# A change to a kernel

A Trainium2 kernel in raw Bass. Each change is traced through the code before it is run; then its result is given, and at the end why.

## The inputs

From the reference program:

~~~python
D_MODEL = 1024
BATCH = 1
SEQ = 1024
DEPTH = 2
PLE_DIM = 256
MIX_WIDTH = D_MODEL
N_EVEN = (DEPTH + 1) // 2
N_ODD = DEPTH // 2
DEEPNORM_ALPHA = (2.0 * DEPTH) ** 0.25
DEEPNORM_BETA = (8.0 * DEPTH) ** -0.25
LN_EPS = 1e-5
RMS_EPS = 1e-6
DN_HEADS = 4
DN_DK = 128
DN_DV = 128
DN_WIDTH = DN_HEADS * DN_DV
DN_QKV = 2 * DN_HEADS * DN_DK + DN_WIDTH
DN_AB = 4 * DN_HEADS
DN_CONV = 5
DN_CHUNK = 64
RK_HEADS = 8
RK_HEAD = 64
RK_WIDTH = RK_HEADS * RK_HEAD
RK_DECAY_LORA = 64
RK_ICLR_LORA = 64
RK_SHIFT = 3 * RK_WIDTH + 2 * RK_DECAY_LORA + RK_ICLR_LORA
RK_GN_EPS = 64e-5
EVEN_SPLITS = [DN_QKV, DN_QKV + DN_AB, DN_QKV + DN_AB + DN_WIDTH, DN_QKV + DN_AB + DN_WIDTH + RK_SHIFT]
EVEN_IN = DN_QKV + DN_AB + DN_WIDTH + RK_SHIFT + RK_WIDTH
RK_SPLITS = [RK_WIDTH, 2 * RK_WIDTH, 3 * RK_WIDTH, 3 * RK_WIDTH + RK_DECAY_LORA, 3 * RK_WIDTH + 2 * RK_DECAY_LORA]
HY_WIDTH = MIX_WIDTH
HY_ORDER = 2
HY_SHORT = 3
HY_EMB = 33
HY_FILTER_WIDTH = 64
HY_TARGET = 1e-2
def setup_inputs(seed=0):
    out = dict(first_inputs(seed))
    for name, value in second_inputs(seed + 1).items():
        if name != "x":
            out[name + "_2"] = value
    return out
def setup_inputs(seed=0):
    import zlib
    import numpy as np
    out = dict(_drawn_inputs(seed))
    spreads = {}
    factors = {'dn_norm': 8.0,
     'rk_w2': 8.0,
     'rk_a0': 8.0,
     'rk_a2': 2.967,
     'rk_k_k': 8.0,
     'rk_k_a': 8.0,
     'rk_r_k': 4.063,
     'rk_ln_w': 8.0,
     'rk_ln_b': 8.0,
     'hy_conv_b': 8.0,
     'hy_ffn_w1': 5.451,
     'hy_ffn_b1': 8.0,
     'hy_ffn_w2': 5.875,
     'hy_ffn_b2': 8.0,
     'hy_ffn_w3': 5.767,
     'hy_ffn_b3': 8.0,
     'hy_ffn_freq': 8.0,
     'hy_ffn_out': 5.511,
     'hy_deltas': 8.0,
     'ple_norm': 4.399,
     'ada_b_2': 3.422,
     'norm1_gain_2': 8.0,
     'mla_q_a_gain_2': 8.0,
     'mla_w_q_b_2': 3.943,
     'mla_kv_a_gain_2': 8.0,
     'mla_q_gain_2': 8.0,
     'mla_k_gain_2': 8.0,
     'nsa_q_gain_2': 8.0,
     'nsa_kc_gain_2': 8.0,
     'nsa_ks_gain_2': 8.0,
     'nsa_kw_gain_2': 8.0,
     'cmp_pos_k_2': 8.0,
     'cmp_w1_k_2': 5.369,
     'cmp_w2_k_2': 5.106,
     'cmp_pos_v_2': 8.0,
     'norm2_gain_2': 8.0}
    for name, (base, spread) in spreads.items():
        noise = np.random.default_rng([zlib.crc32(name.encode()), seed]).standard_normal(out[name].shape)
        drawn = base * np.exp(spread * noise) if base else spread * noise
        out[name] = jnp.asarray(drawn.astype(out[name].dtype))
    for name, factor in factors.items():
        out[name] = (out[name] * factor).astype(out[name].dtype)
    return out
~~~

## The kernel

This version passes the check below. Parts that the changes do not touch are left out, as marked.

~~~python
from contextlib import ExitStack
import numpy as np
import concourse.bass as bass
from concourse import mybir
F32 = mybir.dt.float32
I32 = mybir.dt.int32
F32R = mybir.dt.float32r
BF16 = mybir.dt.bfloat16
ALU = mybir.AluOpType
ACT = mybir.ActivationFunctionType
AX = mybir.AxisListType
ds = bass.ds
# ... lines 13 to 105 left out
class Weights:
    def __init__(self, st, kt, wt, split):
        self.kt, self.wt, self.split = kt, wt, split
        self.raw = st.sb("w", [P, 2, kt, P])
        if split:
            self.hi, self.lo = st.sb("w_hi", [P, 2, kt, P]), st.sb("w_lo", [P, 2, kt, P])
# ... lines 112 to 288 left out
def linear(nc, tag, srcs, kt, wt, nt, dst, kind="copy", side=(), side_row=(0, 0), col=None, width=T,
# ... lines 290 to 293 left out
    with Stage(nc, tag) as st:
# ... lines 295 to 298 left out
        else:
            xs = [st.sb(f"x{n}", [P, kt, width]) for n in range(len(srcs))]
        if split_here:
            his, los = ([st.sb(f"{part}{n}", [P, kt, width]) for n in range(len(srcs))] for part in ("x_hi", "x_lo"))
# ... lines 303 to 306 left out
        weights = Weights(st, kt, wt, split)
# ... lines 308 to 315 left out
        src_in, col_in = [st.sem(f"src_in{k}") for k in range(0 if kept_in else kt)], st.sem("col_in")
# ... lines 317 to 332 left out
        with nc.Block(no_gpsimd_drain=True) as block:
# ... lines 334 to 351 left out
            def _(pe):
                def turn_(i):
                    for u in range(2):
# ... lines 355 to 357 left out
                        for k in range(kt):
# ... lines 359 to 362 left out
                            for h in range(halves):
                                part = slice(h * H2, (h + 1) * H2)
                                pairs = weights.pairs(u, k, hi[:, k, part] if split else None, x[:, k, part])
                                for n, (a, b) in enumerate(pairs):
                                    mm = pe.matmul(ps[:, u, h, :], a, b, start=(k == 0 and n == 0),
                                                   stop=(k == kt - 1 and n == len(pairs) - 1))
                                if k == kt - 1:
# ... lines 370 to 374 left out
            def _(dve):
# ... lines 376 to 379 left out
                if split_here:
                    for k in range(kt):
# ... lines 382 to 471 left out
def norm(nc, tag, src, kt, dst, scale, bias, eps, average, centre=False, gains=None):
    with Stage(nc, tag) as st:
        kept_in, kept_out = isinstance(src, Kept), isinstance(dst, Kept)
        parts_out = kept_out and dst.is_split
        y = dst.t if kept_out and not parts_out else st.sb("y", [P, kt, T])
# ... lines 477 to 481 left out
        if gains is not None:
            gain_t = st.sb("gain", [P, 2, kt])
# ... lines 484 to 489 left out
        x_in = [st.sem(f"x_in{k}") for k in range(0 if kept_in else kt)]
# ... lines 491 to 494 left out
        with nc.Block(no_gpsimd_drain=True) as block:
            @block.sync
            def _(sp):
# ... lines 498 to 502 left out
                if not kept_out:
                    for k in range(kt):
                        sp.wait_ge(out_ready, k + 1)
                        sp.dma_start(rows(dst, k * P), y[:, k, :]).then_inc(stored, 16)
                    sp.wait_ge(stored, 16 * kt)
            @block.tensor
            def _(pe):
                pe.wait_ge(const_in, 16 * consts)
                if centre:
                    for k in range(kt):
                        if x_in:
                            pe.wait_ge(x_in[k], 16)
                        for h in range(2):
                            mm = pe.matmul(pm[:, h, :], avg[:, :], x[:, k, h * H2:(h + 1) * H2],
                                           start=(k == 0), stop=(k == kt - 1))
                    mm.then_inc(mean_done, 1)
                for k in range(kt):
                    pe.wait_ge(squared, k + 1)
                    for h in range(2):
                        mm = pe.matmul(pv[:, h, :], avg[:, :], sq[:, k % 2, h * H2:(h + 1) * H2],
                                       start=(k == 0), stop=(k == kt - 1))
                    mm.then_inc(sq_used, 1)
            @block.scalar
            def _(act):
                for k in range(kt):
# ... lines 528 to 537 left out
                for k in range(kt):
# ... lines 539 to 542 left out
            def _(dve):
                if centre:
                    dve.wait_ge(mean_done, 1)
                    for k in range(kt):
                        dve.tensor_tensor(y[:, k, :], x[:, k, :], flat(pm), ALU.subtract).then_inc(centred, 1)
                dve.wait_ge(sq_used, kt)
# ... lines 549 to 552 left out
                if centre:
                    dve.wait_ge(centred, kt)
                for k in range(kt):
# ... lines 556 to 558 left out
                if parts_out:
                    for k in range(kt):
# ... lines 561 to 564 left out
def linear_conv(nc, tag, x, wt, nt, taps, w, dst, bias=False, silu=False, l2=None, shift=False,
# ... lines 566 to 568 left out
    turns = nt // 2
    with Stage(nc, tag) as st:
# ... lines 571 to 589 left out
        ready, per = (out_ready, 1) if l2 else ((silu_done, 1) if silu else (tap, taps))
# ... lines 591 to 594 left out
        def loop(eng, body):
            body(0)
            if turns > 2:
                with eng.Fori(1, turns - 1) as i:
                    body(i)
            body(turns - 1)
        extra = beside(st) if beside else Beside()
        with nc.Block(no_gpsimd_drain=True) as block:
            @block.sync
            def _(sp):
# ... lines 605 to 609 left out
                with sp.Fori(0, turns) as i:
# ... lines 611 to 615 left out
            def _(pe):
# ... lines 617 to 644 left out
                if l2:
                    squares(1, turns)
                extra.tensor_last(pe)
            @block.scalar
            def _(act):
# ... lines 650 to 678 left out
                if l2:
                    roots(1, turns)
            @block.vector
            def _(dve):
# ... lines 683 to 698 left out
                def convolve(i, u):
# ... lines 700 to 714 left out
                    if not (isinstance(i, int) and i == turns - 1):
# ... lines 716 to 735 left out
                if l2:
                    lengths(1, turns, nt - 1, 16 * (turns - 1))
                extra.vector_last(dve)
            @block.gpsimd
            def _(pool):
                with pool.Fori(0, turns) as i:
# ... lines 742 to 745 left out
                for u in range(2):
                    pool.wait_ge(stored[u], 16 * turns)
# ... lines 748 to 751 left out
def delta_net(nc, tag, qkv, ab, a_log, dt_bias, consts, dst):
    NCH = T // P
    LV = 6
    XN = 2 * LV + 1
    NH = 4
    with Stage(nc, tag) as st:
# ... lines 758 to 765 left out
        first = [st.ps(f"first{d}", [P, NH, P]) for d in range(2)]
        second = [st.ps(f"second{d}", [P, NH, P]) for d in range(2)]
# ... lines 768 to 773 left out
        per = [{n: st.sem(f"{n}{d}") for n in names} for d in range(2)]
        bufs = [{n: st.sb(f"{n}{d}", [P, NH, P]) for n in ("eg", "dt", "kb", "rest", "vn", "vt", "s", "sd", "o")} for d in range(2)]
        turns = [[{n: st.sb(f"{n}{d}{u}", [P, NH, P]) for n in ("ktok", "vb", "kbd", "qd", "pt", "xtf")}
# ... lines 777 to 793 left out
        with nc.Block(no_gpsimd_drain=True) as block_:
# ... lines 795 to 809 left out
            def _(pool):
                for d in range(2):
                    pool.memset(bufs[d]["s"][:, :, :], 0.0).then_inc(zeroed, 1)
                    for u in range(2):
                        pool.memset(turns[d][u]["xtf"][:, :, :], 0.0).then_inc(zeroed, 1)
                pool.wait_ge(const_in, 144)
                pool.wait_ge(zeroed, 6)
                for i in range(-1, NCH + 1):
                    k, c = i - 1, i + 1
                    for d in range(2):
                        s, b = per[d], bufs[d]
# ... lines 821 to 827 left out
                    for d in range(2):
                        s, b, t = per[d], bufs[d], turns[d][c % 2]
# ... lines 830 to 837 left out
                    for n, (lo, hi) in enumerate(((0, 3), (3, LV))):
# ... lines 839 to 846 left out
                        if n == 0:
                            for d in range(2):
                                s, b, t = per[d], bufs[d], turns[d][c % 2]
# ... lines 850 to 858 left out
            def _(dve):
# ... lines 860 to 874 left out
                def sums(d, c):
                    s, b = per[d], bufs[d]
# ... lines 877 to 884 left out
                def scaled_keys(d, c):
                    s, b = per[d], bufs[d]
# ... lines 887 to 891 left out
                    dve.tensor_tensor(b["kb"][:, :, :], keys(d, c), second[d][:, :, :], ALU.mult).then_inc(s["kb"], 1)
                def triangle(d, c):
                    s, b = per[d], bufs[d]
# ... lines 895 to 900 left out
                def corner(d, c):
                    s, b = per[d], bufs[d]
# ... lines 903 to 913 left out
                def next_x(d, i, l):
# ... lines 915 to 927 left out
                    for e in (1 - d, d):
                        dve.tensor_tensor(turns[d][i % 2]["xtf"][block(e), :, block(e)], xt[d][block(e), :, :],
                                          joined[d][block(e), 0, :, :], ALU.add).then_inc(s["x_ready"], 1)
                def rest(d, k):
                    s, b = per[d], bufs[d]
                    dve.wait_ge(s["read"], k + 1)
                    dve.wait_ge(s["v_scaled"], k + 1)
                    dve.tensor_tensor(b["rest"][:, :, :], turns[d][k % 2]["vb"][:, :, :], second[d][:, :, :],
                                      ALU.subtract).then_inc(s["rest"], 1)
                def tail(d, k):
                    s, b = per[d], bufs[d]
                    dve.wait_ge(s["v_new"], k + 1)
                    dve.wait_ge(s["ends"], 2 * k + 2)
                    dve.tensor_tensor(b["vt"][:, :, :], second[d][:, :, :], bl4(ends[d][k % 2][:, 1, :]),
                                      ALU.mult).then_inc(s["v_tail"], 1)
                def weights_qk(d, c):
                    s, b = per[d], bufs[d]
# ... lines 945 to 947 left out
                    dve.tensor_tensor(turns[d][c % 2]["pt"][:, :, :], first[d][:, :, :], b["dt"][:, :, :], ALU.mult).then_inc(s["pt"], 1)
                def values(d, c):
                    s = per[d]
                    dve.wait_ge(s["v_turned"], c + 1)
                    dve.tensor_tensor(turns[d][c % 2]["vb"][:, :, :], first[d][:, :, :], bl4(beta_of(d, c)),
                                      ALU.mult).then_inc(s["v_scaled"], 1)
                def new_state(d, k):
                    s, b = per[d], bufs[d]
                    dve.wait_ge(s["state_add"], k + 1)
                    dve.wait_ge(s["s_faded"], k + 1)
                    dve.tensor_tensor(b["s"][:, :, :], b["sd"][:, :, :], second[d][:, :, :], ALU.add).then_inc(s["s_ready"], 1)
# ... lines 959 to 1005 left out
            def _(act):
# ... lines 1007 to 1013 left out
                def row_decay(d, c):
                    s, b = per[d], bufs[d]
# ... lines 1016 to 1020 left out
                def pair_decay(d, c):
                    s, b = per[d], bufs[d]
# ... lines 1023 to 1030 left out
                def join(d, i):
# ... lines 1032 to 1035 left out
                    act.activation(turns[d][i % 2]["xtf"][early[d], :, late[d]], joined[d][early[d], 0, :, :],
                                   ACT.Copy).then_inc(s["joint"], 1)
                def copy_new(d, k):
                    s, b = per[d], bufs[d]
                    act.wait_ge(s["v_tail"], k + 1)
                    act.activation(b["vn"][:, :, :], second[d][:, :, :], ACT.Copy).then_inc(s["v_copied"], 1)
                def copy_keys(d, c):
# ... lines 1043 to 1046 left out
                    act.activation(turns[d][c % 2]["ktok"][:, :, :], second[d][:, :, :], ACT.Copy).then_inc(s["k_copied"], 1)
                def store(d, k):
                    s, b = per[d], bufs[d]
# ... lines 1050 to 1052 left out
                    act.activation(b["o"][:, :, :], second[d][:, :, :], ACT.Copy).then_inc(s["o_copied"], 1)
# ... lines 1054 to 1093 left out
            def _(pe):
# ... lines 1095 to 1113 left out
                def sums(d, c):
# ... lines 1115 to 1125 left out
                    for h in range(NH):
                        mm = pe.matmul(second[d][:, h, :], beta_of(d, c)[:, h:h + 1].to_broadcast([P, P]), ident[:, :],
                                       start=True, stop=True)
                    mm.then_inc(s["beta"], 1)
                def key_products(d, c):
# ... lines 1131 to 1134 left out
                    for h in range(NH):
                        mm = pe.matmul(first[d][:, h, :], keys(d, c)[:, h, :], bufs[d]["kb"][:, h, :], start=True, stop=True)
# ... lines 1137 to 1151 left out
                def turn_keys(d, c):
# ... lines 1153 to 1156 left out
                    for h in range(NH):
                        mm = pe.transpose(second[d][:, h, :], keys(d, c)[:, h, :], ident[:, :])
# ... lines 1159 to 1175 left out
                def level_z(d, i, l):
# ... lines 1177 to 1184 left out
                    else:
                        for h in range(NH):
                            mm = pe.matmul(joined[d][early[d], 0, h, :], ys[d][late[d], h, :],
                                           turns[d][i % 2]["xtf"][late[d], h, late[d]], start=True, stop=True)
                    mm.then_inc(s["z_done"], 1)
                def read_state(d, k):
                    s, b = per[d], bufs[d]
# ... lines 1192 to 1195 left out
                    for h in range(NH):
                        mm = pe.matmul(second[d][:, h, :], turns[d][k % 2]["kbd"][:, h, :], b["s"][:, h, :], start=True, stop=True)
                    mm.then_inc(s["read"], 1)
                def solve(d, k):
                    s, b = per[d], bufs[d]
# ... lines 1201 to 1203 left out
                    for h in range(NH):
                        mm = pe.matmul(second[d][:, h, :], turns[d][k % 2]["xtf"][:, h, :], b["rest"][:, h, :], start=True, stop=True)
                    mm.then_inc(s["v_new"], 1)
                def outputs(d, k):
                    s, b, t = per[d], bufs[d], turns[d][k % 2]
                    pe.wait_ge(s["v_copied"], k + 1)
                    pe.wait_ge(s["v_tail"], k + 1)
                    pe.wait_ge(s["pt"], k + 1)
                    pe.wait_ge(s["qd"], k + 1)
                    for h in range(NH):
                        pe.matmul(second[d][:, h, :], b["s"][:, h, :], t["qd"][:, h, :], start=True, stop=False)
                        mm = pe.matmul(second[d][:, h, :], b["vn"][:, h, :], t["pt"][:, h, :], start=False, stop=True)
                    mm.then_inc(s["out"], 1)
                def add_state(d, k):
                    s, b, t = per[d], bufs[d], turns[d][k % 2]
# ... lines 1219 to 1221 left out
                    for h in range(NH):
                        mm = pe.matmul(second[d][:, h, :], t["ktok"][:, h, :], b["vt"][:, h, :], start=True, stop=True)
                    mm.then_inc(s["state_add"], 1)
                for i in range(-1, NCH + 1):
# ... lines 1226 to 1261 left out
                    if behind:
                        for d in both:
                            outputs(d, k)
# ... lines 1265 to 1289 left out
RH = 64
RPAIRS = 4
RCH = T // RH
def front(nc, tag, x, fill, wt, a, c, qkv, s_rk, gates, decayed, shared, last_decay):
# ... lines 1294 to 1318 left out
    with Stage(nc, tag) as st:
# ... lines 1320 to 1327 left out
        cw = st.sb("cols", [P, RPAIRS, 5])
# ... lines 1329 to 1700 left out
                    dve.reciprocal(l2i[:, :], l2r[:, :]).then_inc(l2_inv, 1)
                def length_scale(n, f):
                    j, o = qs[n], y[:, ys[n] % 4, f * HT:f * HT + HT]
                    dve.wait_ge(l2_spread, 2 * j + f + 1)
                    dve.wait_ge(squared, j + 1)
                    dve.scalar_tensor_tensor(o, o, scales[:, source[n]:source[n] + 1], spread[:, :, :].rearrange("p b t -> p (b t)"),
                                             ALU.mult, ALU.mult).then_inc(l2_out, 1)
                dve.memset(eps[:, :], RMS_EPS).then_inc(fixed, 1)
                dve.memset(ones[:, :], 1.0).then_inc(fixed, 1)
                dve.memset(pre[:, :, 0:2], 0.0).then_inc(edges, 1)
                dve.memset(pre[:, :, 2 + T:], 0.0).then_inc(edges, 1)
                divide(0)
                for k in range(8):
                    dve.wait_ge(x_in[k], 16)
                    upper(dve, x.hi[:, k, :], raw[:, k, :]).then_inc(upper_x, 1)
                    dve.wait_ge(upper_x, k + 1)
                    lower(dve, x.lo[:, k, :], raw[:, k, :], x.hi[:, k, :]).then_inc(lower_x, 1)
                divide(1)
                dve.wait_ge(edges, 2)
                dve.wait_ge(taps_in, 32)
                dve.tensor_tensor(mu[:, :, 1], mu[:, :, 0], mu[:, :, 2], ALU.add).then_inc(mid_w, 1)
                dve.wait_ge(mid_w, 1)
                dve.tensor_scalar(mu[:, :, 1], mu[:, :, 1], -1.0, 1.0, ALU.mult, ALU.add).then_inc(mid_w, 1)
                dve.wait_ge(mid_w, 2)
                dve.wait_ge(const_in, 112)
                for n in range(NT):
                    i, g = step.get(n, (None, None))
                    if i == 0 and g:
                        norm_keys(g - 1)
                    if i == 0 and g == 0:
                        scale_keys(0)
                    if n - 2 in qs:
                        length_inverse(n - 2)
                    if i == 1 and g < NU:
                        unit_inverse(g)
                    if kind[n] != "g":
                        convolve(n)
                    if n + 2 < NT:
                        divide(n + 2)
                    if n - 3 in qs:
                        length_scale(n - 3, 0)
                    if n - 4 in qs:
                        length_scale(n - 4, 1)
                    if i == 0 and g:
                        products(g - 1, 0)
                    if i == 1 and g < NU:
                        scans(g, 0)
                    if i == 2 and g:
                        products(g - 1, 1)
                    if i == 2 and g < NU - 1:
                        scale_keys(g + 1)
                    if i == 2 and g < NU:
                        scans(g, 1)
                length_scale(NT - 4, 1)
def rwkv(nc, tag, decayed, shared, last_decay, consts, early, yk, early_in, prefetch):
    LV = 6
    XN = 2 * LV - 1
    GROUP = 4
    GT = GROUP * RH
    with Stage(nc, tag) as st:
        ident, masks = st.sb("ident", [P, RH]), st.sb("masks", [P, 2, LV, RH])
        strict, incl = st.sb("strict", [P, 2, RH]), st.sb("incl", [P, 2, RH])
        banks = [[st.ps(f"bank{n}{d}", [P, 2 * RPAIRS, RH]) for n in "aydg"] for d in range(2)]
        const_in, state_zeroed = st.sem("const_in"), st.sem("state_zeroed")
        names = ("in0", "in1", "vb_turned", "vb_copied", "k_turned", "k_copied", "aa", "aa_ready", "off_first", "off_rest", "gt", "g_ready",
                 "y_done", "ys_copied", "z_done", "x_ready", "read", "rest", "u_done", "u_copied", "y_out", "y_copied",
                 "s_decayed", "s_ready")
        per = [{n: st.sem(f"{n}{d}") for n in names} for d in range(2)]
        given = [[early[:, 7 * d:7 * d + 7, :].rearrange("p n (k t) -> p n k t", k=RPAIRS),
                  st.sb(f"in{d}1", [P, 7, RPAIRS, GT])[:, :, :, :]] for d in range(2)]
        bufs = [{n: st.sb(f"{n}{d}", [P, RPAIRS, RH]) for n in ("x", "ys", "rest", "u", "s", "sd")} for d in range(2)]
        turns = [[{n: st.sb(f"{n}{d}{u}", [P, w * RPAIRS, RH]) for n, w in (("vb", 2), ("kt", 1), ("aa", 2), ("xt", 1))}
                  for u in range(2)] for d in range(2)]
        first, second = slice(0, RPAIRS), slice(RPAIRS, 2 * RPAIRS)
        off = [st.sb(f"off{d}", [P, LV, RPAIRS, RH]) for d in range(2)]
        g = [[st.sb(f"g{d}{u}", [P, 2 * RPAIRS, RH]) for u in range(2)] for d in range(2)]
        def piece(d, i, n):
            j = i % GROUP if d == 0 else GROUP - 1 - i % GROUP
            return given[d][i // GROUP % 2][:, n, :, j * RH:(j + 1) * RH]
        def chunk(d, i):
# ... lines 1781 to 1788 stand in the diff
                        mm = pe.matmul(out[own, h, :], a[own, h, :], b[own, h, :], start=(n == 0), stop=(n == len(terms) - 1))
            return mm
        with nc.Block(no_gpsimd_drain=True) as block:
            @block.sync
            def _(sp):
                for a, b in ((ident[:, :], consts["ident64"]), (masks[:, :, :, :], consts["masks64"]),
                             (strict[:, :, :], consts["strict_half"]), (incl[:, :, :], consts["incl64"])):
                    sp.dma_start(a, b).then_inc(const_in, 16)
                def piece_in(q, d, n):
                    at = GT * (q if d == 0 else RCH // GROUP - 1 - q)
                    source = decayed[d][n] if n < 6 else shared[2]
                    sp.dma_start(given[d][q % 2][:, n, :, :], tiled(source)[:, :, at:at + GT]).then_inc(per[d][f"in{q % 2}"], 16)
                def paced(first_level, j):
                    sp.wait_ge(per[0]["y_done"], first_level + j)
                for d in range(2):
                    for n in range(7):
                        piece_in(0, d, n)
                for q in range(1, RCH // GROUP):
                    begun = GROUP * (q - 1) * LV
                    for n in range(7):
                        for d in range(2):
                            if q >= 2 and n == 0:
                                sp.wait_ge(per[d]["y_out"], GROUP * (q - 1))
                            paced(begun + 4, 2 * n + d)
                            piece_in(q, d, n)
                for d in range(2):
                    sp.wait_ge(per[d]["y_out"], RCH - GROUP)
                for j, (slot, source) in enumerate(prefetch):
                    paced((RCH - GROUP) * LV + 4, j)
                    sp.dma_start(early[:, slot, :], source).then_inc(early_in, 16)
            @block.gpsimd
            def _(pool):
                pool.wait_ge(const_in, 64)
                for i in range(RCH):
                    for d in range(2):
                        pool.wait_ge(per[d]["aa_ready"], i + 1)
                        pool.wait_ge(per[d]["y_done"], i * LV)
                        pool.tensor_tensor(off[d][:, 1:, :, :],
                                           turns[d][i % 2]["aa"][:, first, :].unsqueeze(1).to_broadcast([P, LV - 1, RPAIRS, RH]),
                                           masks[:, d, 1:, :].unsqueeze(2).to_broadcast([P, LV - 1, RPAIRS, RH]),
                                           ALU.mult).then_inc(per[d]["off_rest"], 1)
            @block.tensor
            def _(pe):
                pe.wait_ge(const_in, 64)
                pe.wait_ge(state_zeroed, 2)
                one = ident[:, :].unsqueeze(1).to_broadcast([P, RPAIRS, RH])
                def begin(d, i):
                    s = per[d]
                    A, Y, DD, G = banks[d]
                    pe.wait_ge(s[f"in{i // GROUP % 2}"], 112 * (i // GROUP // 2 + 1))
                    pe.wait_ge(s["x_ready"], i * XN)
                    by_head(pe, Y[:, first, :], (piece(d, i, 1), piece(d, i, 0)))
                    by_head(pe, Y[:, second, :], (piece(d, i, 2), piece(d, i, 0))).then_inc(s["aa"], 1)
                    by_head(pe, A[:, first, :], (piece(d, i, 6), one))
                    by_head(pe, A[:, second, :], (piece(d, i, 3), one)).then_inc(s["vb_turned"], 1)
                    by_head(pe, DD[:, first, :], (piece(d, i, 4), one)).then_inc(s["k_turned"], 1)
                def gates(d, i):
                    s, G = per[d], banks[d][3]
                    if i >= 2:
                        pe.wait_ge(s["y_copied"], i - 1)
                    by_head(pe, G[:, first, :], (piece(d, i, 1), piece(d, i, 5)))
                    by_head(pe, G[:, second, :], (piece(d, i, 2), piece(d, i, 5))).then_inc(s["gt"], 1)
                def level_y(d, i, l):
                    s, b = per[d], bufs[d]
                    Y = banks[d][1]
                    if l == 0:
                        pe.wait_ge(s["off_first"], i + 1)
                    else:
                        pe.wait_ge(s["off_rest"], i + 1)
                        pe.wait_ge(s["x_ready"], i * XN + 2 * l)
                    by_head(pe, Y[:, first, :], (off[d][:, l, :, :], b["x"][:, :, :] if l else one)).then_inc(s["y_done"], 1)
                def level_z(d, i, l):
                    s, b, t = per[d], bufs[d], turns[d][i % 2]
                    A, Y, DD, G = banks[d]
                    pe.wait_ge(s["ys_copied"], i * (LV - 1) + l)
                    if l == 1:
                        pe.wait_ge(s["vb_copied"], i + 1)
                        pe.wait_ge(s["k_copied"], i + 1)
                    if l < LV - 1:
                        by_head(pe, DD[:, first, :], (t["xt"], b["ys"]))
                    by_head(pe, A[:, first, :], (b["ys"], t["xt"])).then_inc(s["z_done"], 1)
                def read_state(d, k):
# ... lines 1871 to 1876 stand in the diff
                            ).then_inc(s["read"], 1)
                def solve(d, k):
                    s, b, t = per[d], bufs[d], turns[d][k % 2]
                    G = banks[d][3]
# ... lines 1881 to 1893 stand in the diff
                        if inner:
                            begin(d, i)
                    for d in range(2):
                        if inner:
                            gates(d, i)
                    for d in range(2):
                        if inner:
                            level_y(d, i, 0)
                        if outer:
                            read_state(d, i - 1)
                    for d in range(2):
                        if inner:
                            level_y(d, i, 1)
                    for d in range(2):
                        if outer:
                            solve(d, i - 1)
                        if inner:
                            level_z(d, i, 1)
                    for d in range(2):
# ... lines 1913 to 1923 stand in the diff
                                level_z(d, i, l)
            @block.scalar
            def _(act):
                for i in range(RCH + 1):
                    inner, outer, k = i < RCH, i > 0, i - 1
                    for d in range(2):
                        if inner:
                            s, t = per[d], turns[d][i % 2]
                            A, Y, DD, G = banks[d]
                            act.wait_ge(s["vb_turned"], i + 1)
                            if i >= 2:
                                act.wait_ge(s["y_out"], i - 1)
                            act.activation(t["vb"][:, :, :], A[:, :, :], ACT.Copy).then_inc(s["vb_copied"], 1)
                            act.wait_ge(s["k_turned"], i + 1)
                            act.activation(t["kt"][:, :, :], DD[:, first, :], ACT.Copy).then_inc(s["k_copied"], 1)
                    for d in range(2):
                        if outer:
                            s = per[d]
                            act.wait_ge(s["read"], k + 1)
                            act.wait_ge(s["u_done"], k)
                            act.activation(bufs[d]["rest"][:, :, :], banks[d][3][:, first, :], ACT.Copy).then_inc(s["rest"], 1)
                    for l in range(1, LV):
                        for d in range(2):
                            s = per[d]
                            if inner:
                                act.wait_ge(s["y_done"], i * LV + l + 1)
                                act.wait_ge(s["z_done"], i * (LV - 1) + l - 1)
                                act.activation(bufs[d]["ys"][:, :, :], banks[d][1][:, first, :], ACT.Copy).then_inc(s["ys_copied"], 1)
                        for d in range(2):
                            s = per[d]
                            if outer and l == 1:
# ... lines 1955 to 1961 stand in the diff
                                               ACT.Copy).then_inc(s["y_copied"], 1)
            @block.vector
            def _(dve):
                for d in range(2):
                    dve.memset(bufs[d]["s"][:, :, :], 0.0).then_inc(state_zeroed, 1)
                dve.wait_ge(state_zeroed, 2)
                dve.wait_ge(const_in, 64)
                for i in range(RCH + 1):
                    inner, outer, k = i < RCH, i > 0, i - 1
                    for d in range(2):
                        s, t = per[d], turns[d][i % 2]
                        if inner:
                            dve.wait_ge(s["aa"], i + 1)
                            dve.wait_ge(s["off_rest"], i - 1 if i else 0)
                            if i >= 2:
                                dve.wait_ge(s["read"], i - 1)
                            dve.tensor_tensor(t["aa"][:, :, :], banks[d][1][:, :, :],
                                              strict[:, d, :].unsqueeze(1).to_broadcast([P, 2 * RPAIRS, RH]),
                                              ALU.mult).then_inc(s["aa_ready"], 1)
                            dve.wait_ge(s["aa_ready"], i + 1)
                            dve.wait_ge(s["y_done"], i * LV)
                            dve.tensor_tensor(off[d][:, 0, :, :], t["aa"][:, first, :], pairs(masks[:, d, 0, :]),
                                              ALU.mult).then_inc(s["off_first"], 1)
                    for d in range(2):
                        s, b = per[d], bufs[d]
                        if inner:
                            dve.wait_ge(s["gt"], i + 1)
                            dve.tensor_tensor(g[d][i % 2][:, :, :], banks[d][3][:, :, :],
                                              incl[:, d, :].unsqueeze(1).to_broadcast([P, 2 * RPAIRS, RH]),
                                              ALU.mult).then_inc(s["g_ready"], 1)
                    for d in range(2):
                        s, b, t = per[d], bufs[d], turns[d][i % 2]
                        if inner:
                            dve.wait_ge(s["y_done"], i * LV + 1)
                            dve.tensor_tensor(b["x"][:, :, :], banks[d][1][:, first, :], pairs(ident[:, :]),
                                              ALU.add).then_inc(s["x_ready"], 1)
                            dve.wait_ge(s["off_first"], i + 1)
                            dve.tensor_tensor(t["xt"][:, :, :], off[d][:, 0, :, :], pairs(ident[:, :]),
                                              ALU.add).then_inc(s["x_ready"], 1)
                    for d in range(2):
                        s, b = per[d], bufs[d]
                        if outer:
                            dve.wait_ge(s["s_ready"], k)
                            dve.tensor_tensor(b["sd"][:, :, :], b["s"][:, :, :],
                                              last_decay[:, d, :, ds(chunk(d, k), 1)].to_broadcast([P, RPAIRS, RH]),
                                              ALU.mult).then_inc(s["s_decayed"], 1)
                    for l in range(1, LV):
                        for d in range(2):
                            s, b, t = per[d], bufs[d], turns[d][i % 2]
                            A, Y, DD, G = banks[d]
                            if inner:
                                dve.wait_ge(s["z_done"], i * (LV - 1) + l)
                                dve.wait_ge(s["x_ready"], i * XN + 2 * l)
                                if l < LV - 1:
                                    dve.tensor_tensor(b["x"][:, :, :], b["x"][:, :, :], DD[:, first, :],
                                                      ALU.add).then_inc(s["x_ready"], 1)
                                dve.tensor_tensor(t["xt"][:, :, :], t["xt"][:, :, :], A[:, first, :],
# ... lines 2019 to 2025 stand in the diff
                                                  ALU.add).then_inc(s["s_ready"], 1)
def mixer_prefetch(o_dn, gates, shared):
    own = [(3 * t + n, rows(x, t * P)) for t in range(4) for n, x in enumerate((o_dn[0], o_dn[1], gates))]
    return own + [(12, rows(gates, 5 * P)), (13, rows(shared[0], P))]
def mixer_outputs(nc, tag, mix, early, yk, early_in, early_count, gates, shared, c, dn_cols, rk_cols):
    order = ("d0", "d1", "r0", "d2", "r1", "d3", "r2", "r3")
    NT, NB = len(order), T // P
    rk = [m[0] == "r" for m in order]
    tile = [int(m[1]) for m in order]
    before = [sum(rk[:j]) for j in range(NT + 1)]
    place = [{0: (14, 15, 16, 17), 1: (12, 13, 18, 19), 2: (0, 1, 2, 3), 3: (4, 5, 6, 7)}[t] if r else (3 * t, 3 * t + 1, 3 * t + 2)
             for r, t in zip(rk, tile)]
    with Stage(nc, tag) as st:
        st.sems.append(early_in)
        own, sq = st.sb("own", [P, 6, T]), st.sb("sq", [P, 2, T])
        ident, ones64, centre, one = (st.sb(n, [P, P]) for n in ("ident", "ones64", "centre", "one"))
        dn_w, rk_w, eps = st.sb("dn_w", [P, 4, 3]), st.sb("rk_w", [P, 4, 3]), st.sb("eps", [P, 2])
        root, inv = st.sb("root", [P, 2, 2 * NB]), st.sb("inv", [P, 2, 2 * NB])
        cen = [st.ps(f"cen{u}", [P, 2, H2]) for u in range(2)]
        bonus, spread, cols = st.ps("bonus", [P, H2]), st.ps("spread", [P, NB, P]), st.ps("cols", [P, H2])
        const_in, fixed, loaded = st.sem("const_in"), st.sem("fixed"), [st.sem(f"loaded{t}") for t in range(4)]
        silu_done, summed_y, weighted, centred, squared, summed, rooted, inverted, spread_done, normed, bonus_done, bonus_used, \
            taken, shifted, out, upper_m, lower_m = (
                st.sem(n) for n in ("silu_done", "summed_y", "weighted", "centred", "squared", "summed", "rooted", "inverted",
                                    "spread_done", "normed", "bonus_done", "bonus_used", "taken", "shifted", "out", "upper_m", "lower_m"))
        flat = lambda t: t.rearrange("p h t -> p (h t)")
        def slot(j, n):
            m = place[j][n]
            return early[:, m, :] if m < 14 else own[:, m - 14, :]
        def result(j):
            return slot(j, 3) if rk[j] else slot(j, 0)
        def gate(j):
            return slot(j, 0) if rk[j] else slot(j, 2)
        def col(j, n):
            return (rk_w if rk[j] else dn_w)[:, tile[j], n:n + 1]
        def k_of(j):
            return tile[j] + (4 if rk[j] else 0)
        def silus_before(j):
            return silu_order.index(j) + 1
        silu_order = [j for j in range(NT) if not rk[j]] + [j for j in range(NT) if rk[j]]
        with nc.Block(no_gpsimd_drain=True) as block:
            @block.sync
            def _(sp):
                for t, src in ((ident[:, :], c["ident"]), (one[:, :], c["ones128"]), (ones64[:, :], c["ones64"]),
                               (centre[:, :], c["centre64"]), (dn_w[:, :, :], dn_cols), (rk_w[:, :, :], rk_cols)):
                    sp.dma_start(t, src).then_inc(const_in, 16)
                for j in range(NT):
                    if rk[j]:
                        t = tile[j]
                        for m in place[j]:
                            if t >= 2:
                                sp.wait_ge(lower_m, max(order.index(f"d{m // 3}") + 1 for m in place[j]))
                        for n, src in enumerate((gates[4 * P:8 * P], shared[0], shared[1], shared[2])):
                            if place[j][n] not in (12, 13):
                                sp.dma_start(slot(j, n), rows(src, t * P)).then_inc(loaded[t], 16)
            @block.tensor
            def _(pe):
                def centre_sums(j):
                    r = before[j]
                    if r >= 2:
                        pe.wait_ge(taken, r - 1)
                    for h in range(2):
                        for d in range(2):
                            mm = pe.matmul(cen[r % 2][:, h, :], centre[:, :], yk[:, d, tile[j], h * H2:(h + 1) * H2], start=(d == 0),
                                           stop=(d == 1))
                    mm.then_inc(centred, 1)
                def bonus_sums(j, h):
                    r = before[j]
                    pe.wait_ge(weighted, r + 1)
                    pe.wait_ge(bonus_used, 2 * r + h)
                    pe.matmul(bonus[:, :], ones64[:, :], slot(j, 1)[:, h * H2:(h + 1) * H2], start=True, stop=True).then_inc(bonus_done, 1)
                def squares(j):
                    pe.wait_ge(squared, j + 1)
                    pe.wait_ge(rooted, j)
                    for b in range(NB):
                        if rk[j]:
                            mm = pe.matmul(cols[:, 2 * b:2 * b + 2], sq[:, j % 2, b * P:(b + 1) * P], ones64[:, 0:P:RH], start=True,
                                           stop=True)
                        else:
                            mm = pe.matmul(cols[:, b:b + 1], sq[:, j % 2, b * P:(b + 1) * P], one[:, 0:1], start=True, stop=True)
# ... lines 2106 to 2596 left out
def conv_order():
    h, u = lambda i: [(i, "h_even"), (i, "h_odd")], lambda i: [(i, "u_even"), (i, "u_odd")]
    out = h(0) + [(0, "turn"), (1, "turn"), (0, "u_even"), (2, "turn"), (3, "turn"), (0, "u_odd")] + h(1) + u(1)
    for q in range(3):
        i, turns = 2 * q + 2, [(4 + 2 * q, "turn"), (5 + 2 * q, "turn")] if q < 2 else [None, None]
        out += h(i) + [(q, "back0"), (i, "u_even"), turns[0], (q, "back1"), (i, "u_odd")] + h(i + 1) + [(i + 1, "u_even"), turns[1], (i + 1, "u_odd")]
    return [x for x in out if x] + [(3, "back0"), (3, "back1")]
def long_convs(nc, tag, v_ch, pm, inv_norm, skips, x1, x2, gate, c, z, mix):
# ... lines 2605 to 2607 left out
    with Stage(nc, tag) as st:
# ... lines 2609 to 2613 left out
        first = zz[:, :, :, :, :].rearrange("p r k f c -> p (r k f c)").rearrange("p (n t) -> p n t", t=T)
# ... lines 2615 to 2624 left out
        bank = lambda name: ps[at[name] % 2]
# ... lines 2626 to 2636 left out
        with nc.Block(no_gpsimd_drain=True) as block:
# ... lines 2638 to 2825 left out
            def _(pe):
                def forward(name):
# ... lines 2828 to 2847 left out
                    for k, terms in enumerate(sums):
                        for j, (f, n, x) in enumerate(terms):
                            mm = pe.matmul(out[:, k, :], f(n), x[:, n, :], start=(j == 0), stop=(j == len(terms) - 1))
# ... lines 2851 to 2912 left out
def hyena_constants():
# ... lines 2914 to 2925 left out
    angle = np.outer(order, np.pi * (2 * np.arange(256) + 1) / 2048)
    dft = np.stack([np.cos(angle), np.sin(angle)], 0)
    turned = np.outer(np.pi * (2 * np.arange(256) + 1) / 2048, np.concatenate([np.arange(r, T, 4) for r in range(4)]))
# ... lines 2929 to 3493 left out
        first, n = last_step[u] - len(units[u][3]) + 1, len(units[u][3])
# ... lines 3495 to 3776 left out
        first = 4 * (u % 2)
# ... lines 3778 to 3780 left out
class AttentionShare:
# ... lines 3782 to 3792 left out
    def load_queries(self, sp, q, k, qn, ksw, g, h, sem):
        cols = slice(h * H2, h * H2 + H2)
        heads = qn.rearrange("(h d) t -> d h t", d=64)
        for lo in (0, 64):
            sp.dma_start(q[lo:lo + 64, :, cols], heads[:, 4 * g:4 * g + 4, cols]).then_inc(sem, 16)
# ... lines 3798 to 4590 left out
    first = np.where(np.arange(P)[None] > q, 0, NEG)
# ... lines 4592 to 4725 left out
def first_block(nc, a, c, dram, mod, rope):
# ... lines 4727 to 4729 left out
    with nc.sbuf_tensor("last_decay", [P, 2, RPAIRS, RCH], F32) as last_decay:
# ... lines 4731 to 4741 left out
        after = Following(nc, "oproj", lambda n: a["odd_w"][n])
# ... lines 4743 to 5055 left out
~~~

## The check

Each version is built for the chip and then run in the instruction-level simulator with its race detector on. The run must end, and the outputs must be finite and agree with the reference within bounds. A version can fail by a data race, a semaphore race, a deadlock, NaN or inf, wrong values, a read of memory that it has not written, or a refusal by the build. The simulator fills memory that was never written with NaN and refuses most reads of bytes that still belong to an earlier tile.

## Change 1, to the kernel above

~~~diff
--- before.py
+++ after.py
@@ -1781,8 +1781,8 @@
             return i if d == 0 else RCH - 1 - i
         def pairs(t):
             return t.unsqueeze(1).to_broadcast([P, RPAIRS, RH])
-        def by_head(pe, out, *terms):
-            for h in range(RPAIRS):
+        def by_head(pe, out, *terms, heads=range(RPAIRS)):
+            for h in heads:
                 for n, (a, b) in enumerate(terms):
                     for e in range(2):
                         own = slice(RH * e, RH * e + RH)
@@ -1871,6 +1871,7 @@
                     s, b, t = per[d], bufs[d], turns[d][k % 2]
                     G = banks[d][3]
                     pe.wait_ge(s["s_ready"], k)
+                    pe.wait_ge(s["y_copied"], k)
                     pe.wait_ge(s["vb_copied"], k + 1)
                     pe.wait_ge(s["g_ready"], min(k + 2, RCH))
                     by_head(pe, G[:, first, :], (piece(d, k, 0), b["s"]), (t["aa"][:, second, :], t["vb"][:, first, :])
@@ -1881,13 +1882,18 @@
                     pe.wait_ge(s["rest"], k + 1)
                     pe.wait_ge(s["x_ready"], (k + 1) * XN)
                     by_head(pe, G[:, second, :], (t["xt"], b["rest"])).then_inc(s["u_done"], 1)
-                def outputs(d, k):
+                def state_terms(d, k):
                     s, b, t = per[d], bufs[d], turns[d][k % 2]
-                    G, gk = banks[d][3], g[d][k % 2]
                     pe.wait_ge(s["u_copied"], k + 1)
-                    by_head(pe, G[:, first, :], (t["vb"][:, second, :], b["u"]), (t["kt"], t["vb"][:, first, :]))
-                    by_head(pe, G[:, second, :], (b["s"], piece(d, k, 5)), (b["u"], gk[:, first, :]),
-                            (t["vb"][:, first, :], gk[:, second, :])).then_inc(s["y_out"], 1)
+                    by_head(pe, banks[d][3][:, first, :], (t["vb"][:, second, :], b["u"]), (t["kt"], t["vb"][:, first, :]))
+                def outputs(d, k, heads):
+                    s, b, t = per[d], bufs[d], turns[d][k % 2]
+                    gk = g[d][k % 2]
+                    mm = by_head(pe, banks[d][3][:, second, :], (b["s"], piece(d, k, 5)), (b["u"], gk[:, first, :]),
+                                 (t["vb"][:, first, :], gk[:, second, :]), heads=heads)
+                    if heads[-1] == RPAIRS - 1:
+                        mm.then_inc(s["y_out"], 1)
+                FILL = {3: [(0, range(0, 3))], 4: [(0, range(3, 4)), (1, range(0, 2))], 5: [(1, range(2, 4))]}
                 for i in range(RCH + 1):
                     inner, outer = i < RCH, i > 0
                     for d in range(2):
@@ -1913,11 +1919,15 @@
                         if inner:
                             level_y(d, i, 2)
                         if outer:
-                            outputs(d, i - 1)
+                            state_terms(d, i - 1)
                     if inner:
                         for d in range(2):
                             level_z(d, i, 2)
-                        for l in range(3, LV):
+                    for l in range(3, LV):
+                        if outer:
+                            for d, heads in FILL[l]:
+                                outputs(d, i - 1, heads)
+                        if inner:
                             for d in range(2):
                                 level_y(d, i, l)
                             for d in range(2):
@@ -1955,7 +1965,7 @@
                                 act.wait_ge(s["u_done"], k + 1)
                                 act.wait_ge(s["y_out"], k)
                                 act.activation(bufs[d]["u"][:, :, :], banks[d][3][:, second, :], ACT.Copy).then_inc(s["u_copied"], 1)
-                            if outer and l == 3:
+                            if outer and l == 4 + d:
                                 act.wait_ge(s["y_out"], k + 1)
                                 act.wait_ge(s["s_ready"], k + 1)
                                 act.activation(yk[:, d, :, chunk(d, k) * RH:(chunk(d, k) + 1) * RH], banks[d][3][:, second, :],
@@ -2019,7 +2029,7 @@
                                                   ALU.add).then_inc(s["x_ready"], 1)
                         for d in range(2):
                             s, b = per[d], bufs[d]
-                            if outer and l == 2:
+                            if outer and l == 4 + d:
                                 dve.wait_ge(s["s_decayed"], k + 1)
                                 dve.wait_ge(s["y_out"], k + 1)
                                 dve.tensor_tensor(b["s"][:, :, :], b["sd"][:, :, :], banks[d][3][:, first, :],
~~~

### Trace

1. The hunks, in order.
   - `by_head` gains a keyword `heads`, default `range(RPAIRS)`.
   - `read_state` gains `pe.wait_ge(s["y_copied"], k)`.
   - `outputs` is split. `state_terms` writes G[first]; `outputs(d, k, heads)` writes some heads of G[second] and raises `y_out` only with head 3. `FILL` is new.
   - PE calls `state_terms` at level 2 and the `outputs` pieces at levels 3, 4, 5.
   - ACT's copy into `yk` moves from l == 3 to l == 4 + d.
   - DVE's update of `b["s"]` moves from l == 2 to l == 4 + d.

   G is `banks[d][3]`, [P, 8, 64] fp32, 2048 bytes: one bank for each d.

2. Do the pieces cover each head once, with one `y_out` per chunk? d=0 gets `range(0, 3)` at l=3 and `range(3, 4)` at l=4. d=1 gets `range(0, 2)` at l=4 and `range(2, 4)` at l=5. The last elements are 2, 3, 1 and 3, so `heads[-1] == RPAIRS - 1` holds exactly once per d. `by_head` returns its last `mm`, which is then head 3, e=1, last term. The Trainium skill's TensorE page states that matmuls start and complete in program order, so that increment covers all earlier heads and the earlier `state_terms` too.

3. Accumulation. Inside `by_head` the loop is h, then n, then e, with `start=(n == 0)`. A head's three terms finish before the next head's start, and e=0 and e=1 lie on partitions 0–63 and 64–127, which are different quadrants. Can a later start spoil G[first] or heads already finished? The PSUM page says a start clears the bits of the bank and not its data. No finished group receives another accumulating matmul. The matmuls between the pieces (`level_y`, `level_z`) write Y, DD and A, which are other banks. The sums are therefore the same as before the split.

4. G[first] and G[second] inside iteration i, with k = i-1. `state_terms` waits `u_copied >= k + 1`. ACT issues that copy after the `rest` copy, and `solve` waited for `rest`, so both ACT reads of G have finished. `outputs` holds no waits of its own, but it follows `state_terms` for both d on the PE queue, so G[second] is overwritten only after u has left it. DVE's read of G for `g` ended before `read_state`, through `g_ready >= min(k + 2, RCH)`. Nothing else touches G until `y_out`.

5. After `y_out` reaches k+1: DVE reads G[first] (wait `y_out, k + 1`), then ACT reads G[second] (waits `y_out, k + 1` and `s_ready, k + 1`). These two readers of one bank are serial. The next PE writer in iteration i+1 is `gates(d, i+1)`, which waits `y_copied >= i`, that is k+1. At i=1 `gates` has no wait, but no chunk output exists yet. At i=2 it needs 1, which is chunk 0's copy.

6. The last iteration, i = 16, runs no `gates`. `read_state(d, 15)` writes G[first]. Chunk 14's `yk` copy for d=1 now comes after ACT's last `ys` copy of iteration 15, so no `ys_copied` wait covers it. Could PE write the bank while ACT reads it? The new `pe.wait_ge(s["y_copied"], k)` demands 15, which includes chunk 14. That question is answered by this line for both directions.

7. Deadlock, a middle trip i=5, k=4. PE at l=3 issues outputs(0, heads 0–2), then `level_y`, `level_z`. At l=4 it issues head 3, so `y_out0` reaches 5, then two heads of d=1, then `level_y(4)`, which needs `x_ready` 5·11+8 = 63 from DVE's l=3 work. ACT at l=4 copies ys for both d before it waits for `s_ready0 >= 5`. DVE at l=4 does the x and xt updates after `z_done` 5·5+4 = 29, whose matmul needs only those ys copies, then updates s0. ACT goes on to l=5. PE at l=5 gives `y_out1` 5 before `level_y(5)`, which waits `x_ready` 65 from DVE's l=4. ACT copies ys of l=5, DVE finishes l=5, updates s1, and ACT copies y1. No wait points forward. DVE's l=4 work needs nothing from ACT's y copy.

8. First and last trips. At i=0 `outer` is false, so no fill, copy or update runs, while the inner levels still run. At i=16 only the outer parts run: `y_out0` and `y_out1` reach 16, DVE updates at l=4 and l=5, ACT copies, and `y_copied` ends at 16 for each d. All sixteen `yk` chunks are written.

9. State `b["s"]`. `outputs` reads it as late as l=5 for d=1. DVE's write waits `y_out >= k + 1`, so it follows the reads. The next `read_state` waits `s_ready >= k`, and the next `sd` multiplication waits `s_ready >= k`, which also orders the reuse of `sd` after the old addition read it. `s_decayed >= k + 1` still guards the addition.

10. Buffers now read later. `b["u"]` is rewritten by ACT only after `y_out >= k`. `t["vb"]` at iteration i is written after `y_out >= i - 1`, which is chunk i-2 finished; `kt` is written after that on ACT, and its reader `state_terms(i-2)` precedes the same increment. `g[d][i % 2]` is rewritten after `gt >= i + 1`, an increment of a matmul later in PE order than outputs(i-2); DVE also waited for that chunk's `y_out` itself. `t["xt"]` is read by `solve`, which was not moved.

11. Do input pieces get reloaded under a late `outputs`? SP waits `y_out >= GROUP * (q - 1)` for each d before its n == 0 load. For q=2 that is 4, chunks 0–3 complete; for q=3 it is 8. The increments come in iterations 4 and 8, while those pieces are first needed at i=8 and i=12. The prefetch into `early` waits `y_out >= 12` for both d, and `early` serves q=0 and q=2, chunks 0–3 and 8–11. `paced` uses `y_done`, whose count of six per chunk is unchanged.

12. Semaphores and form. `y_out` has PE as its only source and `y_copied` ACT, with one increment per chunk, so no threshold can be met by another increment. The keyword-only `heads` fits all old calls, operands keep their shapes and memories, and no buffer is added. `gk`, `b` and `t` are defined in the new `outputs`.

13. Weighing. No fault was found on any trip. The riskiest new access is the d=1 `yk` copy after the last `ys` copy, beside `read_state` in the final trip; `pe.wait_ge(s["y_copied"], k)` closes it. Late reads of s, u, g, vb and the input pieces are all held by `y_out`, now on the final matmul. The forecast is a pass.

Verdict before the run: it passes the check (chance of passing: 93 in 100).

### Result

The version passed the check. It also gave the right result on a Trainium2 chip.

## Why change 1 passed

A near version failed with a data race:

~~~text
PsumBankConflict: PSUM bank conflict (core 0): PE WRITE(rk_bankg1) and the earlier Activation READ(rk_bankg1) both use PSUM bank 7, partitions 0-31, and nothing orders them: the earlier instruction is Activation instruction #702 and engine PE is only synchronized with Activation instructions through #701.
Prior Instruction I-19410 : ACT Activation wait:S[rk_s_ready1]>=15 out=[dt.float32@kept_held_set+18496:[[22528, 128], [1024, 4], [1, 64]]] in=[dt.float32@rk_bankg1_set+256:[[512, 128], [1, 256]], 0, 1, 0] func=ActivationFunctionType.Copy  update:S[rk_y_copied1]++1
[cut]
~~~

From that version to this one:

~~~diff
--- before.py
+++ after.py
@@ -1872,4 +1872,5 @@
                     G = banks[d][3]
                     pe.wait_ge(s["s_ready"], k)
+                    pe.wait_ge(s["y_copied"], k)
                     pe.wait_ge(s["vb_copied"], k + 1)
                     pe.wait_ge(s["g_ready"], min(k + 2, RCH))
~~~

The weak place is the last trip. In iterations 2 to 15, `gates(d, i)` is the first PE write to bank G, and its `y_copied >= i - 1` orders it behind the `yk` copy of chunk i - 2, made in the iteration before. At i = 16 no `gates` runs and `read_state(d, 15)` writes G[first] first.

The change moved the d=1 copy to l == 5, after ACT's last `ys` copies of iteration 15. PE's `ys_copied` waits therefore stop one ACT instruction short of it. `s_ready >= 15` does not help, because the copy itself waits for that value and runs afterwards. The d=0 copy at l == 4 precedes the l == 5 `ys` copies, so the later `ys_copied` wait covers it.

The near version lacks only `pe.wait_ge(s["y_copied"], k)`. Its message names Activation #702, the `y_copied1` copy waiting `s_ready1 >= 15` (chunk 14), reading `rk_bankg1`, with PE synchronized only through #701. The printed part does not name the PE instruction; by the code it is `read_state(1, 15)`, the first PE write to that bank after the copy, and the later `solve(1, 15)` waits for a `rest` copy that ACT issues behind the `yk` copy. With k = 15 the line requires that copy's increment.

The rule is in the message and on the PSUM page: two engines may not touch one bank and quadrant unordered, even at different columns.

The trace in hindsight. The forecast was right. Step 6 decided it: it found that iteration 16 has no `gates`, that the d=1 copy of chunk 14 follows the last `ys` copy, and that the new `y_copied` wait demands 15. The near version's message confirms this for `rk_bankg1`.

Recounted: XN = 11; at i = 5 the thresholds are 63, 29 and 65; `y_out` and `y_copied` end at 16; SP's waits are 4, 8 and 12.

Step 6's "for both directions" is right, though d=0 was already covered by the l == 5 `ys` copies. The simulator pass settles steps 7 and 10 for its checker; the chip run was reported right as well. The values of `T` (hence RCH = 16) and the dtype of `st.ps` stand in left-out lines; the message's stride of 1024 in the `yk` output and its `dt.float32` with a row of 512 agree with the trace.

To carry over. When a PSUM read is moved later on its engine, find the next writer of that bank on every trip, above all the last one, where the instruction that carried the wait may not run; a wait that covers the reader's completion (on its own increment or, as for d=0 here, on a later one of its engine, or through another engine that waited for it) must stand before that writer.
